# A change to a kernel

A Trainium2 kernel in raw Bass. Each change is traced through the code before it is run; then its result is given, and at the end why.

## The inputs

From the reference program:

~~~python
D_MODEL = 1024
BATCH = 1
SEQ = 1024
DEPTH = 2
CHUNK = 64
N_MIXERS = 3
HEAD_DIM = 64
ROPE_THETA = 10000.0
NORM_EPS = 1e-6
SWA_HEADS = D_MODEL // HEAD_DIM
SWA_KV_HEADS = SWA_HEADS // 8
SWA_GROUP = SWA_HEADS // SWA_KV_HEADS
SWA_WINDOW = 128
SWA_WINDOW_CHUNKS = SWA_WINDOW // CHUNK
SWA_KEYS = SWA_WINDOW_CHUNKS * CHUNK
SWA_Q_WIDTH = SWA_HEADS * HEAD_DIM
SWA_KV_WIDTH = SWA_KV_HEADS * HEAD_DIM
GMLP_BLOCK = 128
GMLP_WIDTH = 2 * D_MODEL
GMLP_GROUPS = 8
GMLP_GROUP_WIDTH = GMLP_WIDTH // GMLP_GROUPS
SB_HEADS = D_MODEL // HEAD_DIM
SB_BLOCK = 128
MLP_HIDDEN = 4 * D_MODEL
N_SWA_LAYERS = (DEPTH + N_MIXERS - 1) // N_MIXERS
N_GMLP_LAYERS = (DEPTH + N_MIXERS - 2) // N_MIXERS
N_SB_LAYERS = (DEPTH + N_MIXERS - 3) // N_MIXERS
MAX_POS_OFFSET = 4096
kernel_name = 'hybrid_chunk_causal_swa_gmlp_stickbreaking_trunk'
~~~

The reference program's inputs, by name, type and shape:

~~~text
x: float32 [1, 1024, 1024]
c: float32 [1, 1024]
positions: int32 [1, 1024]
norm1_gain: float32 [2, 1024]
norm2_gain: float32 [2, 1024]
mod_w: float32 [2, 1024, 6144]
mod_b: float32 [2, 6144]
swa_w_qkv: float32 [1, 1024, 1280]
swa_q_gain: float32 [1, 64]
swa_k_gain: float32 [1, 64]
swa_sinks: float32 [1, 16]
swa_w_o: float32 [1, 1024, 1024]
gmlp_w_uv: float32 [1, 1024, 4096]
gmlp_v_gain: float32 [1, 2048]
gmlp_w_s: float32 [1, 8, 128, 128]
gmlp_s_bias: float32 [1, 8, 128]
gmlp_w_o: float32 [1, 2048, 1024]
sb_w_qkv: float32 [0, 1024, 3072]
sb_w_o: float32 [0, 1024, 1024]
mlp_w1: float32 [2, 1024, 4096]
mlp_w2: float32 [2, 4096, 1024]
~~~

## The kernel

This version passes the check below. Parts that the changes do not touch are left out, as marked.

~~~python
import concourse.bass as bass
from concourse import mybir
from contextlib import ExitStack
D = 1024
S = 1024
P = 128
KC = D // P
HALF = 512
HEADS, KV, HD = 16, 2, 64
GROUP = HEADS // KV
CHUNK = 64
NCH = S // CHUNK
PAD = CHUNK
# ... lines 14 to 17 left out
EPS = 1e-6
MAGIC = 12582912.0
TWO_PI_1 = 6.28125
TWO_PI_2 = 0.0019350051879882812
TWO_PI_3 = 3.019915981956753e-07
# ... lines 23 to 29 stand in the diff
U_MLP = [U_WO + KC, 0]
U_GV = U_MLP[0] + MLP_UNITS
U_GU = U_GV + VCH
U_MLP[1] = U_GU + 2 * 2 * KC
UNITS = U_MLP[1] + MLP_UNITS
SKIPPED = KC * FAST
W_MLP = [U_MLP[0], U_MLP[1] + SKIPPED]
# ... lines 37 to 48 left out
def build(nc, x_in, c_in, pos_in, weights, mod_w, cols, mats, ws_in, bias_in, q_dram, v_dram, out):
# ... lines 50 to 54 left out
    with ctx:
        def sb(name, shape, dt=f32, where=ctx):
            return where.enter_context(nc.sbuf_tensor(name, shape, dt))
        def sem(name):
            return ctx.enter_context(nc.semaphore(name))
        x = sb("x", [P, KC, S])
        w_raw = sb("w_raw", [P, 2, KC, P])
        w_hi = sb("w_hi", [P, 2, KC, P], f32r)
        w_lo = sb("w_lo", [P, 2, KC, P], f32r)
        ident = sb("ident", [P, P])
# ... lines 65 to 77 left out
        h_hi = sb("h_hi", [P, KC, S], f32r)
        h_lo = sb("h_lo", [P, KC, S], f32r)
        with ExitStack() as attn:
            kf = sb("kf", [HD, KV, PAD + S], f32, attn)
            vt = sb("vt", [P, PAD + S], f32, attn)
            v_s = sb("v_s", [P, NCH, P], f32, attn)
            with ExitStack() as rope:
                cos = sb("cos", [P, S], f32, rope)
                sin = sb("sin", [P, S], f32, rope)
                qa = sb("qa", [P, 2, S], f32, rope)
                qb = sb("qb", [P, 2, S], f32, rope)
                oa = sb("oa", [P, 2, S], f32, rope)
                ob = sb("ob", [P, 2, S], f32, rope)
# ... lines 91 to 114 left out
        tmp = sb("tmp", [P, 2, S])
        mod_t = sb("mod_t", [P, 2, S])
        sumsq = mod_t[:, 1, :]
        pp = [ctx.enter_context(nc.psum_tensor(f"pp{i}", [P, S], f32)) for i in range(4)]
# ... lines 119 to 121 left out
        kgain = colt[:, o + 2:o + 3]
        qgain_a, qgain_b = qgain[:, 0:1], qgain[:, 1:2]
# ... lines 124 to 127 left out
        sel_q = colt[:, sink0 + 8:sink0 + 12]
        sel_k = colt[:, sink0 + 12:sink0 + 14]
        raw_in = [sem("raw_in0"), sem("raw_in1")]
        hi_done, lo_done = sem("hi_done"), sem("lo_done")
        gemm = sem("gemm")
        evac = [sem("evac0"), sem("evac1")]
# ... lines 134 to 138 left out
        cexp, angle, trig = sem("cexp"), sem("angle"), sem("trig")
        mt_in = [sem("mt_in0"), sem("mt_in1")]
        mt_used = sem("mt_used")
        mf_used = sem("mf_used")
        mod_mm, mod_done = sem("mod_mm"), sem("mod_done")
        sq_done, ss_done = sem("sq_done"), sem("ss_done")
        half_mm, xa_done = sem("half_mm"), sem("xa_done")
        sqa_done, ssa_done = sem("sqa_done"), sem("ssa_done")
        ss_mm, sd_done, rs_done = sem("ss_mm"), sem("sd_done"), sem("rs_done")
        rb_done, bc_done = sem("rb_done"), sem("bc_done")
# ... lines 149 to 156 stand in the diff
        sc_mm, p_max, p_exp, p_tot = sem("sc_mm"), sem("p_max"), sem("p_exp"), sem("p_tot")
        p_sum, p_norm, p_tr = sem("p_sum"), sem("p_norm"), sem("p_tr")
        p_cp = [sem("p_cp0"), sem("p_cp1")]
        vw, pv_mm, o_hi, o_lo = (sem(n) for n in ("vw", "pv_mm", "o_hi", "o_lo"))
        sinks_in, vw_zero = sem("sinks_in"), sem("vw_zero")
# ... lines 162 to 185 left out
        def columns_of(half):
            return slice(HALF * half, HALF * half + HALF)
# ... lines 188 to 192 left out
        def down_weight(w, t0, t1):
            slot = 1 if t0 < 4 else 0
# ... lines 195 to 205 left out
        def mlp_pair(layer, g, h):
            return g * 4 + (U_MLP[layer] // 2 + 2 * h)
# ... lines 208 to 213 left out
        def _(sp):
            sp.dma_start(cond[:, 0, :], c_in).then_inc(c_ld, 16)
            sp.dma_start(colt[:, :], cols).then_inc(const_in, 16)
            sp.dma_start(ones[:, :], mats[:, 1, :]).then_inc(const_in, 16)
            sp.dma_start(ident[:, :], mats[:, 0, :]).then_inc(const_in, 16)
            sp.dma_start(qa[:, 0, :].bitcast(i32), pos_in).then_inc(pos_s, 16)
            for i in range(4):
                sp.dma_start(x[:, 2 * i:2 * i + 2, :], x_in[:, 2 * i:2 * i + 2, :]).then_inc(x_ld[i], 16)
# ... lines 222 to 228 stand in the diff
                sp.dma_start(w_raw[:, s, :, :], weights[pair * 2 + (s + skip)]).then_inc(raw_in[s], 16)
            def load_down(layer, g, h, q):
                s = 1 - q % 2
                if q < 2:
                    sp.wait_ge(lo_done, mlp_pair(layer, g, h) * 2 + (4 + q))
                else:
                    sp.wait_ge(d_lo, phase(layer, g, h, 4 * DOWN_PAIRS, 4 * (q - 1) + 1))
                sp.dma_start(w_raw[:, s, :, :].rearrange("p (m c) f -> p m c f", m=2),
                             weights[bass.ds(g * 16 + (W_MLP[layer] + KC + 2 * q), 2), :, 4 * h:4 * h + 4, :]
                             .rearrange("m p c f -> p m c f")).then_inc(d_in[s], 16)
            def load_up(layer, g, h, r):
                n = 4 * h + r
                s = r % 2
                pair = g * 4 + (U_MLP[layer] // 2 + n // 2)
                if r == 2:
                    sp.wait_ge(d_lo, phase(layer, g, h, 4 * DOWN_PAIRS, 1))
                elif r == 5:
                    sp.wait_ge(d_lo, phase(layer, g, h, 4 * DOWN_PAIRS, 4 * 3 + 1))
                else:
                    sp.wait_ge(lo_done, pair * 2 + (s - 1))
                sp.dma_start(w_raw[:, s, :, :],
                             weights[g * 16 + (W_MLP[layer] + n + KC * (n // KC))]).then_inc(raw_in[s], 16)
            def load_mlp(layer):
                sp.wait_ge(lo_done, U_MLP[layer] + 1)
                with sp.Fori(0, FAST) as g:
                    for h in range(2):
                        for r in (2, 3, 4):
                            load_up(layer, g, h, r)
                        for q in range(DOWN_PAIRS):
                            load_down(layer, g, h, q)
# ... lines 259 to 280 stand in the diff
                sp.dma_start(qf[:, g, :], q_dram[n, g]).then_inc(qf_in[g], 16)
            sp.wait_ge(q_out, 16 * 8 * 4)
            sp.wait_ge(k_roped, 2)
            for g in range(KV):
                load_q(g, 0, g)
# ... lines 286 to 292 stand in the diff
            with sp.Fori(U_MLP[0] // 2 + 4 * FAST + 1, U_MLP[1] // 2 + 1) as pair:
                for s in range(2):
                    load_block(pair, s, SKIPPED)
            load_mlp(1)
            with sp.Fori(U_MLP[1] // 2 + 4 * FAST + 1, UNITS // 2) as pair:
                for s in range(2):
                    load_block(pair, s, 2 * SKIPPED)
            for n in range(KC):
                sp.wait_ge(evac[n % 2], (UNITS - KC + n) // 2 + 1)
                sp.dma_start(out[n], x[:, n, :]).then_inc(saved, 16)
            sp.wait_ge(saved, 16 * KC)
        @block.gpsimd
        def _(pool):
            def split_lo(pair, s):
                pool.wait_ge(hi_done, pair * 2 + (s + 1))
                nc.gpsimd.tensor_tensor(out=w_lo[:, s, :, :], in0=w_raw[:, s, :, :],
                                        in1=w_hi[:, s, :, :].bitcast(f32), op=ALU.subtract).then_inc(lo_done, 1)
            nc.gpsimd.memset(kf[:, 0, 0:PAD], 0.0).then_inc(pads, 1)
            nc.gpsimd.memset(kf[:, 1, 0:PAD], 0.0).then_inc(d_lo, 1)
            nc.gpsimd.memset(vt[:, 0:PAD], 0.0).then_inc(pads, 1)
# ... lines 313 to 316 left out
            def normalise(t, b):
                pool.wait_ge(p_sum, t + 1)
                nc.gpsimd.tensor_tensor(out=pr[:, b, :, 0:P], in0=pr[:, b, :, 0:P],
                                        in1=small[:, b, 3, :].unsqueeze(2).to_broadcast([P, 4, P]),
                                        op=ALU.mult).then_inc(p_norm, 1)
# ... lines 322 to 324 left out
            def down_sums(layer, g, h, q):
# ... lines 326 to 330 left out
                nc.gpsimd.tensor_tensor(out=s1, in0=a21, in1=a22, op=ALU.add).then_inc(d_sum, 1)
                nc.gpsimd.tensor_tensor(out=s3, in0=a11, in1=a21, op=ALU.subtract).then_inc(d_sum, 1)
                pool.wait_ge(d_sum, base + 1)
                nc.gpsimd.tensor_tensor(out=s2, in0=s1, in1=a11, op=ALU.subtract).then_inc(d_sum, 1)
                pool.wait_ge(d_sum, base + 3)
                nc.gpsimd.tensor_tensor(out=s4, in0=a12, in1=s2, op=ALU.subtract).then_inc(d_sum, 1)
                pool.wait_ge(d_sum, base + 4)
            def down_low(layer, g, h, q, part):
                pool.wait_ge(d_hi, phase(layer, g, h, 4 * DOWN_PAIRS, 4 * q + part + 1))
                nc.gpsimd.tensor_tensor(out=down_target(w_lo, part), in0=down_source(part, q),
                                        in1=down_target(w_hi, part).bitcast(f32), op=ALU.subtract).then_inc(d_lo, 1)
# ... lines 342 to 365 left out
        def _(act):
            def split_hi(pair, s):
                act.wait_ge(raw_in[s], pair * 16 + 16)
                if not static(pair) or pair:
                    act.wait_ge(gemm, pair * 2 + (s - 1))
                nc.scalar.activation(w_hi[:, s, :, :], w_raw[:, s, :, :], ACT.Copy).then_inc(hi_done, 1)
            def load_mod(q, slot):
                if not static(q) or q >= 2:
                    act.wait_ge(mt_used, q - 1)
                late = 0 if static(q) and q < RING_MLP else 2 * KC
                act.dma_start(mod_t[:, slot, :], mod_w[q + (2 * KC + late)]).then_inc(mt_in[slot], 16)
            def square(k, s):
                nc.scalar.activation(tmp[:, s, :], x[:, bass.ds(k, 1), :].rearrange("p a s -> p (a s)"),
                                     ACT.Square).then_inc(sq_done, 1)
            def deviations(n, half):
                act.wait_ge(ss_mm, 2 * n + half + 1)
                nc.scalar.activation(root[:, 4 * half:4 * half + 4], pp[2][:, HALF * half:HALF * half + 4], ACT.Sqrt,
                                     bias=eps, scale=1.0 / D).then_inc(sd_done, 1)
# ... lines 384 to 390 left out
            def closing(pair, n):
                def square_half(s, half):
                    act.wait_ge(*((evac[s], pair + 1) if half else (xa_done, 2 * n - 1 + s)))
                    nc.scalar.activation(tmp[:, s, columns_of(half)], x[:, KC - 2 + s, columns_of(half)],
                                         ACT.Square).then_inc(sq_done if half else sqa_done, 1)
# ... lines 396 to 404 left out
                act.wait_ge(gemm, pair * 2 + 1)
# ... lines 406 to 409 left out
                act.wait_ge(gemm, pair * 2 + 2)
# ... lines 411 to 417 left out
                with act.Fori(0, KC // 2) as i:
# ... lines 419 to 421 left out
            nc.scalar.activation(cond[:, 1, :], cond[:, 0, :], ACT.Exp, scale=-1.0).then_inc(cexp, 1)
# ... lines 423 to 426 left out
                    act.wait_ge(ss_done, k - 1)
                square(k, k % 2)
            act.wait_ge(const_in, 48)
            for half in range(2):
                deviations(0, half)
# ... lines 432 to 500 stand in the diff
                act.wait_ge(p_max, t + 1)
                if not static(t) or t >= 4:
                    act.wait_ge(p_tr, t - 3)
                for r in range(4):
                    ins = nc.scalar.activation(pr[:, b, r, lo:], sc[:, r // 2, r % 2, lo:], ACT.Exp,
                                               bias=small[:, b, 0, r:r + 1])
                ins.then_inc(p_exp, 1)
            def probs_copy(t, n):
# ... lines 509 to 511 left out
                nc.scalar.activation(pt[:, 1, :], pp[1][:, HALF:], ACT.Copy).then_inc(p_cp[1], 1)
            def out_high(n, e):
                act.wait_ge(pv_mm, n * 2 + 2)
                nc.scalar.activation(h_hi[:, :, bass.ds(n * CHUNK, CHUNK)],
                                     pp[2][:, HALF * e:HALF * e + HALF].rearrange("p (h t) -> p h t", t=CHUNK),
                                     ACT.Copy).then_inc(o_hi, 1)
            def window(n, e):
                if not static(n) or n >= 2:
                    act.wait_ge(pv_mm, n * 2 - 2)
                nc.scalar.activation(v_w[:, e, :].rearrange("p (g c) -> p g c", g=2)[:, :, 0:HD],
                                     v_s[:, bass.ds(n, 1), :].rearrange("p a (g c) -> p (a g) c", g=KV),
                                     ACT.Copy).then_inc(vw, 1)
# ... lines 524 to 533 left out
            act.wait_ge(v_cp, 4)
# ... lines 535 to 543 left out
            def residual(pair0, first=0, count=4, split=True, squares=True):
                with act.Fori(first, first + count) as i:
                    for s in range(2):
                        if split:
                            act.wait_ge(gemm, (i + pair0) * 2 + (s + 1))
                            split_hi(i + (pair0 + 1), s)
                        if squares:
                            act.wait_ge(evac[s], i + (pair0 + 1))
# ... lines 552 to 558 left out
            def down_high(layer, g, h, q, part):
# ... lines 560 to 565 left out
                else:
                    act.wait_ge(gemm, mlp_pair(layer, g, h) * 2 + (4 if part < 2 else 5))
                nc.scalar.activation(down_target(w_hi, part), down_source(part, q), ACT.Copy).then_inc(d_hi, 1)
            def up_relu(layer, g, h, r):
                s = r % 2
                act.wait_ge(gemm, mlp_pair(layer, g, h) * 2 + (r + 1))
                src = pp[3] if r == 0 else pp[1 - s]
                nc.scalar.activation(tmp[:, s, :], src[:, :], ACT.Relu).then_inc(relu, 1)
            def quad_high(layer, g, h, i, first, last):
                nc.scalar.activation(c_hi[:, i, first:last, :], c_f[:, i, first:last, :],
                                     ACT.Copy).then_inc(c_high, 1)
# ... lines 577 to 579 left out
            def odd_high(layer, g, h, i):
                act.wait_ge(c_quad, pair_of(layer, g, h, i) * 2 + 2)
                act.wait_ge(evac[1], mlp_pair(layer, g, h) + (i + 1))
# ... lines 583 to 587 left out
            def mlp(layer):
# ... lines 589 to 594 left out
                with act.Fori(0, FAST) as g:
                    for h in range(2):
# ... lines 597 to 603 left out
                        act.wait_ge(gemm, pair * 2 + 2)
# ... lines 605 to 726 left out
        def _(dve):
            chain = [0]
            def own(ins):
                chain[0] += 1
                ins.then_inc(dv, 1)
                dve.wait_ge(dv, chain[0])
# ... lines 733 to 787 left out
            def closing(pair, n, gate):
                def residual_half(s, half):
                    dve.wait_ge(*((gemm, pair * 2 + s + 1) if half else (half_mm, 2 * n - 1 + s)))
                    xn = x[:, KC - 2 + s, columns_of(half)]
                    V.scalar_tensor_tensor(out=xn, in0=pp[s][:, columns_of(half)], scalar=mod[:, gate, KC - 2 + s:KC - 1 + s],
                                           in1=xn, op0=ALU.mult, op1=ALU.add).then_inc(evac[s] if half else xa_done, 1)
                def add_half(s, half):
# ... lines 795 to 797 left out
                    V.tensor_tensor(out=sumsq[:, columns_of(half)], in0=sumsq[:, columns_of(half)],
                                    in1=tmp[:, s, columns_of(half)], op=ALU.add).then_inc(ss_done if half else ssa_done, 1)
                def scaled(k, s, half):
                    if not static(k) or k >= 2:
                        dve.wait_ge(h_done, k + (split_count(n, half, 0) - 2))
                    V.scalar_tensor_tensor(out=tmp[:, s, columns_of(half)],
                                           in0=x[:, bass.ds(k, 1), columns_of(half)].rearrange("p a s -> p (a s)"),
                                           scalar=amp[:, n, bass.ds(k, 1)], in1=pp[2][:, columns_of(half)],
                                           op0=ALU.mult, op1=ALU.mult).then_inc(t_done, 1)
                def low(k, s, half):
                    dve.wait_ge(nh_done, k + split_count(n, half, 0))
                    h_k = h_hi[:, bass.ds(k, 1), columns_of(half)].rearrange("p a s -> p (a s)")
                    V.scalar_tensor_tensor(out=h_lo[:, bass.ds(k, 1), columns_of(half)].rearrange("p a s -> p (a s)"),
                                           in0=tmp[:, s, columns_of(half)], scalar=mod[:, 3 * n, bass.ds(k, 1)],
                                           in1=h_k.bitcast(f32), op0=ALU.add, op1=ALU.subtract).then_inc(h_done, 1)
# ... lines 813 to 853 left out
            for part in range(2):
                acc = mod_acc[:, :] if part == 0 else tmp[:, 0, :]
                for k in range(KC):
# ... lines 857 to 860 left out
                    if k == 0:
                        V.tensor_scalar(acc, mod_first[:, q, :], cond[:, 2, 0:1], None, ALU.mult).then_inc(mf_used, 1)
                    else:
                        V.scalar_tensor_tensor(out=acc, in0=mod_first[:, q, :], scalar=cond[:, 2, k:k + 1],
                                               in1=acc, op0=ALU.mult, op1=ALU.add).then_inc(mf_used, 1)
# ... lines 866 to 868 left out
            for part in range(2):
                dve.wait_ge(mod_mm, part + 1)
                V.tensor_reduce(out=col_sum[:, :], in_=pp[3][:, :].rearrange("p (k c) -> p k c", c=P), axis=X,
                                op=ALU.add).then_inc(col_summed, 1)
                dve.wait_ge(col_summed, part + 1)
                V.tensor_tensor(out=mod[:, part, :], in0=col_sum[:, :], in1=mod_b(part), op=ALU.add).then_inc(mod_done, 1)
# ... lines 875 to 877 left out
            own(V.tensor_scalar(sin[:, :], cos[:, :], inv_freq, None, ALU.mult))
            own(V.tensor_scalar(cos[:, :], sin[:, :], 1.0 / TWO_PI, MAGIC, ALU.mult, ALU.add))
            own(V.tensor_scalar(cos[:, :], cos[:, :], MAGIC, None, ALU.subtract))
            for part in (TWO_PI_1, TWO_PI_2, TWO_PI_3):
                own(V.scalar_tensor_tensor(out=sin[:, :], in0=cos[:, :], scalar=-part, in1=sin[:, :],
                                           op0=ALU.mult, op1=ALU.add))
            own(V.tensor_scalar(sin[:, :], sin[:, :], -PI, PI, ALU.max, ALU.min))
            own(V.scalar_tensor_tensor(out=cos[:, :], in0=sin[:, :], scalar=-1.0, in1=sin[:, :],
                                       op0=ALU.mult, op1=ALU.max))
            V.tensor_scalar(cos[:, :], cos[:, :], -1.0, PI / 2, ALU.mult, ALU.add).then_inc(angle, 1)
            mod_q = [0]
            def mods(count):
                for _ in range(count):
# ... lines 891 to 936 stand in the diff
                if not static(t) or t >= 4:
                    dve.wait_ge(p_norm, t - 3)
                V.tensor_reduce(out=small[:, b, 2, :], in_=pr[:, b, :, :], axis=X, op=ALU.add).then_inc(p_tot, 1)
                dve.wait_ge(p_tot, t + 1)
                V.reciprocal(small[:, b, 3, :], small[:, b, 2, :]).then_inc(p_sum, 1)
            def maxima(t, b):
                lo = PAD if static(t) and t < 2 else 0
# ... lines 944 to 949 left out
            def probs_copy(t, n):
# ... lines 951 to 953 left out
                V.tensor_copy(pt[:, 0, :], pp[1][:, 0:HALF]).then_inc(p_cp[0], 1)
            def out_low(n, e):
                cs = bass.ds(n * CHUNK, CHUNK)
                dve.wait_ge(o_hi, n + 1)
                V.tensor_tensor(out=h_lo[:, :, cs],
                                in0=pp[2][:, HALF * e:HALF * e + HALF].rearrange("p (h t) -> p h t", t=CHUNK),
                                in1=h_hi[:, :, cs].bitcast(f32), op=ALU.subtract).then_inc(o_lo, 1)
# ... lines 961 to 968 left out
                if b % 2 and (not static(t) or t >= 5):
                    out_low(m * 2 + ((b - 1) // 2 - 2), ((b - 1) // 2) % 2)
            dve.wait_ge(evac[0], U_WO // 2)
            dve.wait_ge(v_cp, 4)
            for g in range(KV):
                V.tensor_copy(score_tile(g)[:, :, :, P:P + 1],
                              colt[:, sink0 + 4 * g:sink0 + 4 * g + 4].rearrange("p (a b k) -> p a b k", a=2, b=2)).then_inc(sinks_in, 1)
            dve.wait_ge(sinks_in, 2)
            dve.wait_ge(q_out, 16 * 8 * 4)
            dve.wait_ge(kf_in, 16 * 4)
            V.memset(v_w[:, :, :], 0.0).then_inc(vw_zero, 1)
            for m in range(2):
                for b in range(4):
                    step(m, b)
            with dve.Fori(2, NCH // 2 - 1) as m:
                for b in range(4):
                    step(m, b)
            for b in range(8):
                step(NCH // 2 - 1, b)
            def residual(pair0, n0, gate, first=0, count=4, late=None, zeroed=None, squares=True):
                with dve.Fori(first, first + count) as i:
                    for s in range(2):
# ... lines 991 to 997 left out
                        dve.wait_ge(gemm, (i + pair0) * 2 + (s + 1))
                        V.scalar_tensor_tensor(out=xn, in0=pp[s][:, :], scalar=mod[:, gate, bass.ds(i * 2 + s, 1)],
                                               in1=xn, op0=ALU.mult, op1=ALU.add).then_inc(evac[s], 1)
# ... lines 1001 to 1010 left out
            def quad(layer, g, h, r, half, out, counter):
                s = r % 2
                src = pp[3] if r == 0 else pp[1 - s]
                V.scalar_tensor_tensor(out=out, in0=src[:, columns_of(half)], scalar=0.0, in1=tmp[:, s, columns_of(half)],
                                       op0=ALU.max, op1=ALU.mult).then_inc(counter, 1)
            def f32_of(i, c):
                return c_f[:, i, c, :]
            def diff(i, out, a, b):
                V.tensor_tensor(out=f32_of(i, out), in0=a, in1=b, op=ALU.subtract).then_inc(c_diff, 1)
            def quad_low(layer, g, h, i, event, first, last):
                dve.wait_ge(c_high, pair_of(layer, g, h, i) * 4 + event)
                V.tensor_tensor(out=c_lo[:, i, first:last, :], in0=c_f[:, i, first:last, :],
                                in1=c_hi[:, i, first:last, :].bitcast(f32), op=ALU.subtract).then_inc(c_low, 1)
            def even_unit(layer, g, h, i):
# ... lines 1025 to 1029 left out
                dve.wait_ge(evac[0], mlp_pair(layer, g, h) + (i + 1))
# ... lines 1031 to 1033 left out
            def odd_unit(layer, g, h, i):
# ... lines 1035 to 1038 left out
                dve.wait_ge(evac[1], mlp_pair(layer, g, h) + (i + 1))
# ... lines 1040 to 1049 left out
            def down_evacuate(layer, g, h, q):
                banks = (pp[q % 2][:, 0:HALF], pp[q % 2][:, HALF:], pp[2][:, columns_of(q % 2)])
                for t in range(PRODUCTS):
# ... lines 1053 to 1057 left out
                    V.scalar_tensor_tensor(out=xn, in0=banks[BANK[t]], scalar=mod[:, 6 * layer + GATE2, 2 * q + m:2 * q + m + 1],
                                           in1=xn, op0=ALU.mult, op1=ALU.add).then_inc(d_ev, 1)
            def mlp(layer):
# ... lines 1061 to 1078 left out
                def up(i, s, tile):
# ... lines 1080 to 1083 left out
                    V.scalar_tensor_tensor(out=tmp[:, s, :], in0=tile[:, :], scalar=0.0, in1=tmp[:, s, :],
                                           op0=ALU.max, op1=ALU.mult).then_inc(evac[s], 1)
# ... lines 1086 to 1165 left out
        def _(pe):
            T = nc.tensor
            def ready(pair, s):
                pe.wait_ge(lo_done, pair * 2 + (s + 1))
                if not static(pair) or pair:
                    pe.wait_ge(evac[s], pair)
# ... lines 1172 to 1180 left out
            def unit(pair, s, hi, lo, chunk_ready=None, hooks=None, tile=None):
                ready(pair, s)
                for k in range(KC):
                    if chunk_ready:
                        pe.wait_ge(chunk_ready[0], chunk_ready[1] + k)
                    last = products(s, k, hi, lo, tile=tile)
                    if hooks and k in hooks:
                        hooks[k]()
                last.then_inc(gemm, 1)
            def normed_pair(pair):
                ready(pair, 0)
                ready(pair, 1)
                for k in range(KC + LAG):
                    if k < KC:
                        pe.wait_ge(h_done, k + 1)
                        last = products(0, k, h_hi, h_lo)
                        if k == KC - 1:
                            last.then_inc(gemm, 1)
                    if k >= LAG:
                        last = products(1, k - LAG, h_hi, h_lo)
                last.then_inc(gemm, 1)
            def closing_pair(pair, hi, lo, n, columns=None):
                for half in range(2):
                    for s in range(2):
# ... lines 1205 to 1214 left out
                        last.then_inc(gemm if half else half_mm, 1)
            def opening_pair(pair, n, tiles=(None, None)):
# ... lines 1217 to 1220 left out
                for half in range(2):
                    for k in range(KC + LAG):
                        if half == 0 and k == LAG:
                            ready(pair, 1)
                            if tiles[1] is not None:
                                pe.wait_ge(evac[0], pair)
                        if k < KC:
                            pe.wait_ge(h_done, split_count(n, half, k))
                            last = products(0, k, h_hi, h_lo, (half,), tiles[0])
                            if half and k == KC - 1:
                                last.then_inc(gemm, 1)
# ... lines 1232 to 1237 left out
                last.then_inc(gemm, 1)
            def mod_columns(part, counter, count, acc=None, tile=None):
                pe.wait_ge(counter, count)
                if part is not None:
                    pe.wait_ge(mod_done, part)
                acc = mod_acc[:, :] if acc is None else acc
                for k in range(KC):
                    last = T.transpose((pp[3] if tile is None else tile)[:, P * k:P * k + P], acc[:, P * k:P * k + P],
                                       ident[:, :])
                last.then_inc(mod_mm, 1)
            def token_sums(heads, select, counter):
                for b in range(KC):
                    last = T.matmul(pp[2][:, heads * b:heads * b + heads], tmp[:, 0, P * b:P * b + P], select,
                                    start=True, stop=True)
                last.then_inc(counter, 1)
# ... lines 1253 to 1256 left out
            def token_squares(n, half):
                pe.wait_ge(*((ss_done, squares(n)) if half or not n else (ssa_done, 2 * n)))
                for b in range(4):
                    last = T.matmul(pp[2][:, HALF * half + b:HALF * half + b + 1],
                                    sumsq[:, HALF * half + P * b:HALF * half + P * b + P], ones[:, 0:1],
                                    start=True, stop=True)
                last.then_inc(ss_mm, 1)
            def spread_norm(n, half):
                pe.wait_ge(rb_done, 2 * n + half + 1)
                for b in range(4 * half, 4 * half + 4):
                    last = T.transpose(pp[2][:, P * b:P * b + P], mod_t[:, 0, P * b:P * b + P], ident[:, :])
                last.then_inc(bc_done, 1)
            pe.wait_ge(const_in, 48)
            for half in range(2):
                token_squares(0, half)
            mod_columns(0, mf_used, KC)
# ... lines 1273 to 1309 stand in the diff
                    pe.wait_ge(p_exp, t - 1)
                for r in range(4):
                    last = T.matmul(score_tile(g)[:, r // 2, r % 2, 0:P], qf[:, g, P * r:P * r + P],
                                    kf[:, g, bass.ds(n * CHUNK, P)], start=True, stop=True)
                last.then_inc(sc_mm, 1)
            def turn(t, n, b):
                g = b % 2
                pe.wait_ge(p_norm, t + 1)
                if not static(n) or n:
                    pe.wait_ge(p_cp[g], n)
                for r in range(4):
                    last = T.transpose(pp[1][:, HALF * g + P * r:HALF * g + P * r + P], pr[:, b, r, 0:P], ident[:, :])
                last.then_inc(p_tr, 1)
            def mix(n, g, e):
# ... lines 1324 to 1328 left out
                T.matmul(pp[2][:, HALF * e:HALF * e + HALF], v_w[:, e, P * g:P * g + P], pt[:, g, :],
                         start=g == 0, stop=g == 1).then_inc(pv_mm, 1)
            def step(m, b):
                t = m * 4 + b
                if not static(t) or t + 1 < 2 * NCH:
                    scores(t + 1, m * 2 + (b + 1) // 2, (b + 1) % 2)
                if not static(t) or 3 <= t < 2 * NCH + 3:
                    mix(m * 2 + ((b + 1) // 2 - 2), (b + 1) % 2, ((b + 1) // 2) % 2)
                if not static(t) or 2 <= t < 2 * NCH + 2:
                    turn(t - 2, m * 2 + (b // 2 - 1), (b + 2) % 4)
# ... lines 1339 to 1345 stand in the diff
                    step(m, b)
            with pe.Fori(2, NCH // 2 - 1) as m:
                for b in range(4):
                    step(m, b)
            for b in range(7):
                step(NCH // 2 - 1, b)
            pe.wait_ge(o_lo, NCH)
            for late in range(2):
                with pe.Fori(U_WO // 2 + 2 * late, U_WO // 2 + 2 * late + 1) as pair:
                    for s in range(2):
                        unit(pair, s, h_hi, h_lo)
                if late == 0:
                    unit(U_WO // 2 + 1, 0, h_hi, h_lo)
                    unit(U_WO // 2 + 1, 1, h_hi, h_lo, hooks={5: lambda: mod_columns(4, mf_used, 3 * KC)})
            closing_pair(U_WO // 2 + 3, h_hi, h_lo, 1, lambda: mod_columns(5, mf_used, 4 * KC))
# ... lines 1361 to 1375 left out
            def down_products(layer, g, h, q):
                banks = (pp[q % 2][:, 0:HALF], pp[q % 2][:, HALF:], pp[2][:, columns_of(q % 2)])
                for t in range(PRODUCTS):
# ... lines 1379 to 1383 left out
                    if t == 0 and q < 2:
                        pe.wait_ge(evac[1 - q], mlp_pair(layer, g, h) + 2)
# ... lines 1386 to 1391 left out
                    for i in range(2):
                        slot, k = (1, 2 * t + i) if t < 4 else (0, 2 * (t - 4) + i)
# ... lines 1394 to 1398 left out
            def mlp(layer):
# ... lines 1400 to 1404 left out
                with pe.Fori(0, FAST) as g:
                    for h in range(2):
# ... lines 1407 to 1409 left out
                        unit(pair + 2, 0, h_hi, h_lo, tile=pp[3],
                             hooks={5: lambda: gate_columns(g)} if h and layer == 0 else None)
# ... lines 1412 to 1421 left out
            def v_turn(c, s, pair):
                pe.wait_ge(evac[s], pair + 1)
# ... lines 1424 to 1454 left out
            for kb in range(2):
# ... lines 1456 to 1460 left out
                with pe.Fori(1, 4) as i:
                    for s in range(2):
                        unit(kb * KC + i + U_GU // 2, s, h_hi, h_lo,
                             hooks={4: lambda: blend(kb * KC + i * 2 + (s - 1), 1 - s, kb, i + (s - 1))})
                hid_units(kb * KC + (U_GU // 2 + 4), kb * KC + HID_G, close=3 if kb else None,
                          hooks={2: lambda: blend(kb * KC + 7, 1, kb, 3)})
            mlp(1)
def kernel(x, c, positions, norm1_gain, norm2_gain, mod_w, mod_b, swa_w_qkv, swa_q_gain, swa_k_gain,
# ... lines 1469 to 1498 left out
    kgain = np.concatenate([f["kg"][0][:HD // 2]] * 2 + [f["kg"][0][HD // 2:]] * 2)
# ... lines 1500 to 1528 left out
~~~

## The check

Each version is built for the chip and then run in the instruction-level simulator with its race detector on. The run must end, and the outputs must be finite and agree with the reference within bounds. A version can fail by a data race, a semaphore race, a deadlock, NaN or inf, wrong values, a read of memory that it has not written, or a refusal by the build. The simulator fills memory that was never written with NaN and refuses most reads of bytes that still belong to an earlier tile. The race detector takes semaphore waits and drains, with what follows from them, as order. Queue order serves between TensorE's matmuls and transposes, except in the row-tile case below; on another engine it does not order a compute instruction's write after an earlier compute instruction's read, whatever the distance. It also counts as data races, when nothing orders them, two engines on one PSUM bank and 32-partition quadrant, reads included; two matmuls from different row tiles of one tiling mode into one bank and quadrant; and two Pool instructions in which different Q7 cores both read or both write the same 16 partitions, the cores being counted from each operand's start partition. A wait on an engine's compute instruction covers its earlier compute instructions. Most reads of SBUF or PSUM bytes last written under another tensor's name are refused, padding included.

## Change 1, to the kernel above

~~~diff
--- before.py
+++ after.py
@@ -23,7 +23,7 @@
 PI = 3.1415925
 TWO_PI = 6.283185307179586
 LAG = 3
-U_Q, U_K, U_V = 0, KC, KC + 1
+U_K, U_Q, U_V = 0, 1, KC + 1
 U_WO = KC + 2
 FAST = MLP_GROUPS - 1
 MLP_UNITS = KC * FAST + 2 * KC
@@ -149,8 +149,8 @@
         t_done, nh_done, h_done = sem("t_done"), sem("nh_done"), sem("h_done")
         q_sq, q_sum, q_ss, q_sd = sem("q_sq"), sem("q_sum"), sem("q_ss"), sem("q_sd")
         q_rc, q_rb, q_bc, q_cs = sem("q_rc"), sem("q_rb"), sem("q_bc"), sem("q_cs")
-        k_normed, k_swap, k_roped, kf_in = sem("k_normed"), sem("k_swap"), sem("k_roped"), sem("kf_in")
-        q_roped, q_out = sem("q_roped"), sem("q_out")
+        k_swap, k_roped, kf_in = sem("k_swap"), sem("k_roped"), sem("kf_in")
+        q_roped, q_out, q_turned = sem("q_roped"), sem("q_out"), sem("q_turned")
         pads = sem("pads")
         v_tr, v_cp = sem("v_tr"), sem("v_cp")
         qf_in = [sem("qf_in0"), sem("qf_in1")]
@@ -222,7 +222,7 @@
             for q in range(2 * KC):
                 if q == KC:
                     for s in range(2):
-                        sp.dma_start(w_raw[:, s, :, :], weights[s]).then_inc(raw_in[s], 16)
+                        sp.dma_start(w_raw[:, s, :, :], weights[(KC, 0)[s]]).then_inc(raw_in[s], 16)
                 sp.dma_start(mod_first[:, q, :], mod_w[q]).then_inc(mf_in[q], 16)
             def load_block(pair, s, skip=0):
                 sp.wait_ge(lo_done, pair * 2 + (s - 1))
@@ -259,22 +259,23 @@
                         load_up(layer, g, h, 5)
                 sp.wait_ge(d_lo, phase(layer, FAST, 0, 4 * DOWN_PAIRS, 1))
             def save_q(j):
-                sp.wait_ge(q_roped, j + 1)
+                sp.wait_ge(q_cs, 2 * j + 2)
                 for i in range(4):
                     head = 4 * (j % 2) + i
                     for part, src in ((0, oa), (1, ob)):
                         sp.dma_start(q_dram[:, j // 2, 32 * part:32 * part + 32, head, :].rearrange("n d t -> d n t"),
-                                     src[32 * i:32 * i + 32, j % 2, :].rearrange("d (n t) -> d n t", t=CHUNK)).then_inc(q_out, 16)
-            with sp.Fori(1, 3) as pair:
+                                     src[32 * i:32 * i + 32, 1 - j % 2, :].rearrange("d (n t) -> d n t", t=CHUNK)).then_inc(q_out, 16)
+            with sp.Fori(1, 4) as pair:
                 for s in range(2):
-                    load_block(pair, s)
-            for j in range(3):
-                save_q(j)
-                for s in range(2):
-                    load_block(3 + j, s)
-            load_block(6, 0)
+                    load_block(pair, s, -1)
+            save_q(0)
+            load_block(4, 0, -1)
+            load_block(4, 1)
+            save_q(1)
+            for s in range(2):
+                load_block(5, s)
+            save_q(2)
             save_q(3)
-            load_block(6, 1)
             def load_q(t, n, g):
                 if not static(t) or t >= 2:
                     sp.wait_ge(sc_mm, t - 1)
@@ -286,7 +287,7 @@
             with sp.Fori(1, NCH) as n:
                 for g in range(KV):
                     load_q(n * 2 + g, n, g)
-            with sp.Fori(7, U_MLP[0] // 2 + 1) as pair:
+            with sp.Fori(6, U_MLP[0] // 2 + 1) as pair:
                 for s in range(2):
                     load_block(pair, s)
             load_mlp(0)
@@ -432,69 +433,70 @@
             split_hi(0, 0)
             split_hi(0, 1)
             norm(0)
-            def head_roots(j, heads):
-                act.wait_ge(q_ss, j + 1)
+            def head_roots(c, heads):
+                act.wait_ge(q_ss, c + 1)
                 nc.scalar.activation(root[:, 0:heads * KC], pp[2][:, 0:heads * KC], ACT.Sqrt,
                                      bias=eps, scale=1.0 / HD).then_inc(q_sd, 1)
-                act.wait_ge(q_rc, j + 1)
+                act.wait_ge(q_rc, c + 1)
                 spread = tmp[:, 1, :].rearrange("p (b r h d) -> p b r h d", b=KC, h=heads, d=HD // 2)
                 for r in range(4 // heads):
                     ins = nc.scalar.activation(spread[:, :, r, :, :],
                                                inv[:, 0:heads * KC].rearrange("p (b h) -> p b h", h=heads)
                                                .unsqueeze(3).to_broadcast([P, KC, heads, HD // 2]), ACT.Copy)
                 ins.then_inc(q_rb, 1)
+            def first_half(j):
+                act.wait_ge(gemm, U_Q + 2 * j + 1)
+                if j >= 2:
+                    act.wait_ge(q_turned, j - 1)
+                nc.scalar.activation(qa[:, 1 - j % 2, :], pp[1][:, :], ACT.Copy).then_inc(evac[1], 1)
+                split_hi(j + 1, 1)
+                act.wait_ge(evac[1], j + 1)
+                nc.scalar.activation(tmp[:, 0, :], qa[:, 1 - j % 2, :], ACT.Square).then_inc(q_sq, 1)
             load_mod(0, 0)
             load_mod(1, 1)
-            for j in range(4):
-                slot = j % 2
-                act.wait_ge(gemm, 2 * j + 1)
-                split_hi(j + 1, 0)
-                if j >= 2:
-                    act.wait_ge(q_roped, j - 1)
-                nc.scalar.activation(qa[:, slot, :], pp[0][:, :], ACT.Copy).then_inc(evac[0], 1)
-                if j:
-                    load_mod(4 * j, 0)
-                load_mod(4 * j + 2, 0) if j == 0 else load_mod(4 * j + 1, 1)
-                act.wait_ge(gemm, 2 * j + 2)
-                split_hi(j + 1, 1)
-                nc.scalar.activation(qb[:, slot, :], pp[1][:, :], ACT.Copy).then_inc(evac[1], 1)
-                if j:
-                    act.wait_ge(q_roped, j)
-                act.wait_ge(evac[0], j + 1)
-                nc.scalar.activation(tmp[:, 0, :], qa[:, slot, :], ACT.Square).then_inc(q_sq, 1)
-                act.wait_ge(evac[1], j + 1)
-                nc.scalar.activation(tmp[:, 1, :], qb[:, slot, :], ACT.Square).then_inc(q_sq, 1)
-                load_mod(4 * j + 3, 1) if j == 0 else load_mod(4 * j + 2, 0)
-                if j == 0:
-                    act.wait_ge(angle, 1)
-                    nc.scalar.activation(cos[:, :], cos[:, :], ACT.Sin).then_inc(trig, 1)
-                    nc.scalar.activation(sin[:, :], sin[:, :], ACT.Sin).then_inc(trig, 1)
-                head_roots(j, 4)
-                if j:
-                    load_mod(4 * j + 3, 1)
             act.wait_ge(gemm, U_K + 1)
-            act.wait_ge(q_roped, 3)
-            nc.scalar.activation(qa[:, 0, :], pp[0][:, :], ACT.Copy).then_inc(evac[0], 1)
-            act.wait_ge(q_roped, 4)
-            act.wait_ge(evac[0], U_K // 2 + 1)
-            nc.scalar.activation(tmp[:, 0, :], qa[:, 0, :], ACT.Square).then_inc(q_sq, 1)
-            split_hi(5, 0)
-            head_roots(4, KV)
-            act.wait_ge(k_normed, 1)
+            nc.scalar.activation(tmp[:, 0, :], pp[0][:, :], ACT.Square).then_inc(q_sq, 1)
+            nc.scalar.activation(qa[:, 0, :], pp[0][:, :], ACT.Copy, scale=kgain).then_inc(evac[0], 1)
+            split_hi(1, 0)
+            act.wait_ge(evac[0], 1)
             act.dma_start(qb[0:64, 0, :], qa[64:128, 0, :]).then_inc(k_swap, 16)
             act.dma_start(qb[64:128, 0, :], qa[0:64, 0, :]).then_inc(k_swap, 16)
+            act.wait_ge(angle, 1)
+            nc.scalar.activation(cos[:, :], cos[:, :], ACT.Sin).then_inc(trig, 1)
+            nc.scalar.activation(sin[:, :], sin[:, :], ACT.Sin).then_inc(trig, 1)
+            head_roots(0, KV)
+            load_mod(2, 0)
+            load_mod(3, 1)
+            first_half(0)
+            for j in range(4):
+                slot = 1 - j % 2
+                act.wait_ge(gemm, U_Q + 2 * j + 2)
+                nc.scalar.activation(qb[:, slot, :], pp[0][:, :], ACT.Copy).then_inc(evac[0], 1)
+                act.wait_ge(q_bc, j + 1)
+                act.wait_ge(evac[0], j + 2)
+                nc.scalar.activation(tmp[:, 1, :], qb[:, slot, :], ACT.Square).then_inc(q_sq, 1)
+                split_hi(j + 2, 0)
+                if j == 0:
+                    act.wait_ge(k_roped, 2)
+                    for g in range(KV):
+                        for part in range(2):
+                            act.dma_start(kf[32 * part:32 * part + 32, g, PAD:],
+                                          oa[64 * part + 32 * g:64 * part + 32 * g + 32, 0, :]).then_inc(kf_in, 16)
+                if j < 3:
+                    load_mod(4 * j + 4, 0)
+                    load_mod(4 * j + 5, 1)
+                head_roots(j + 1, 4)
+                if j < 3:
+                    load_mod(4 * j + 6, 0)
+                    load_mod(4 * j + 7, 1)
+                    first_half(j + 1)
             act.wait_ge(gemm, U_V + 1)
             nc.scalar.activation(vt[:, PAD:], pp[1][:, :], ACT.Copy).then_inc(evac[1], 1)
             split_hi(5, 1)
             for j in range(4):
                 act.wait_ge(v_tr, j + 1)
                 nc.scalar.activation(v_s[:, 4 * j:4 * j + 4, :],
-                                     pp[3][:, 0:HALF].rearrange("p (n c) -> p n c", n=4), ACT.Copy).then_inc(v_cp, 1)
-            act.wait_ge(k_roped, 2)
-            for g in range(KV):
-                for part in range(2):
-                    act.dma_start(kf[32 * part:32 * part + 32, g, PAD:],
-                                  oa[64 * part + 32 * g:64 * part + 32 * g + 32, 0, :]).then_inc(kf_in, 16)
+                                     pp[1][:, columns_of(j % 2)].rearrange("p (n c) -> p n c", n=4), ACT.Copy).then_inc(v_cp, 1)
             def exps(t, b):
                 lo = PAD if static(t) and t < 2 else 0
                 sc = score_tile(b % 2)
@@ -891,46 +893,45 @@
                     q = mod_q[0]
                     mod_step(q, q % KC, q % 2, q // 2 + 1)
                     mod_q[0] += 1
-            def head_reciprocals(j, heads):
-                dve.wait_ge(q_sd, j + 1)
+            def head_reciprocals(c, heads):
+                dve.wait_ge(q_sd, c + 1)
                 V.reciprocal(inv[:, 0:heads * KC], root[:, 0:heads * KC]).then_inc(q_rc, 1)
-                dve.wait_ge(q_bc, j + 1)
+            head_reciprocals(0, KV)
+            mods(2)
+            dve.wait_ge(trig, 2)
+            dve.wait_ge(k_swap, 32)
+            own(V.tensor_tensor(out=oa[:, 0, :], in0=qa[:, 0, :], in1=cos[:, :], op=ALU.mult))
+            own(V.tensor_tensor(out=qb[:, 0, :], in0=qb[:, 0, :], in1=sin[:, :], op=ALU.mult))
+            for r, op in ((slice(0, 64), ALU.subtract), (slice(64, 128), ALU.add)):
+                own(V.tensor_tensor(out=oa[r, 0, :], in0=oa[r, 0, :], in1=qb[r, 0, :], op=op))
+            dve.wait_ge(q_bc, 1)
+            V.tensor_tensor(out=oa[:, 0, :], in0=oa[:, 0, :], in1=pp[2][:, :], op=ALU.mult).then_inc(k_roped, 2)
+            mods(2)
             for j in range(4):
-                slot = j % 2
-                if j == 2:
+                slot = 1 - j % 2
+                a, b, c, d = (t[:, slot, :] for t in (qa, qb, oa, ob))
+                def turn(out, src, gain, by):
+                    own(V.scalar_tensor_tensor(out=out, in0=src, scalar=gain, in1=by, op0=ALU.mult, op1=ALU.mult))
+                dve.wait_ge(q_sq, 2 * j + 3)
+                V.tensor_tensor(out=tmp[:, 0, :], in0=tmp[:, 0, :], in1=tmp[:, 1, :], op=ALU.add).then_inc(q_sum, 1)
+                dve.wait_ge(*((kf_in, 16 * 4) if j == 1 else (q_out, 16 * 8 * max(j - 1, 0))))
+                turn(c, a, qgain_a, cos[:, :])
+                turn(d, b, qgain_b, sin[:, :])
+                own(V.tensor_tensor(out=c, in0=c, in1=d, op=ALU.subtract))
+                head_reciprocals(j + 1, 4)
+                turn(d, b, qgain_b, cos[:, :])
+                turn(a, a, qgain_a, sin[:, :])
+                V.tensor_tensor(out=d, in0=d, in1=a, op=ALU.add).then_inc(q_turned, 1)
+                if j == 1:
                     mod_part(2)
-                mods(2)
-                dve.wait_ge(q_sq, 2 * (j + 1))
-                V.tensor_tensor(out=tmp[:, 0, :], in0=tmp[:, 0, :], in1=tmp[:, 1, :], op=ALU.add).then_inc(q_sum, 1)
-                mods(1)
-                head_reciprocals(j, 4)
-                if j == 0:
-                    dve.wait_ge(trig, 2)
-                V.tensor_tensor(out=tmp[:, 0, :], in0=cos[:, :], in1=pp[2][:, :], op=ALU.mult).then_inc(q_cs, 1)
-                V.tensor_tensor(out=tmp[:, 1, :], in0=sin[:, :], in1=pp[2][:, :], op=ALU.mult).then_inc(q_cs, 1)
-                dve.wait_ge(q_cs, 2 * j + 2)
-                if j >= 2:
-                    dve.wait_ge(q_out, 16 * 8 * (j - 1))
-                def turn(dst, src, gain, by):
-                    own(V.scalar_tensor_tensor(out=dst[:, slot, :], in0=src[:, slot, :], scalar=gain, in1=tmp[:, by, :],
-                                               op0=ALU.mult, op1=ALU.mult))
-                turn(oa, qa, qgain_a, 0)
-                turn(ob, qb, qgain_b, 1)
-                own(V.tensor_tensor(out=oa[:, slot, :], in0=oa[:, slot, :], in1=ob[:, slot, :], op=ALU.subtract))
-                turn(qb, qb, qgain_b, 0)
-                turn(qa, qa, qgain_a, 1)
-                V.tensor_tensor(out=ob[:, slot, :], in0=qb[:, slot, :], in1=qa[:, slot, :], op=ALU.add).then_inc(q_roped, 1)
-                mods(1)
-            head_reciprocals(4, KV)
-            V.scalar_tensor_tensor(out=qa[:, 0, :], in0=qa[:, 0, :], scalar=kgain, in1=pp[2][:, :],
-                                   op0=ALU.mult, op1=ALU.mult).then_inc(k_normed, 1)
-            dve.wait_ge(k_normed, 1)
-            own(V.tensor_tensor(out=tmp[:, 0, :], in0=qa[:, 0, :], in1=cos[:, :], op=ALU.mult))
-            dve.wait_ge(q_out, 16 * 8 * 3)
-            dve.wait_ge(k_swap, 32)
-            own(V.tensor_tensor(out=tmp[:, 1, :], in0=qb[:, 0, :], in1=sin[:, :], op=ALU.mult))
-            for r, op in ((slice(0, 64), ALU.subtract), (slice(64, 128), ALU.add)):
-                V.tensor_tensor(out=oa[r, 0, :], in0=tmp[r, 0, :], in1=tmp[r, 1, :], op=op).then_inc(k_roped, 1)
+                if j < 3:
+                    mods(2)
+                dve.wait_ge(q_turned, j + 1)
+                dve.wait_ge(q_bc, j + 2)
+                V.tensor_tensor(out=c, in0=c, in1=pp[2][:, :], op=ALU.mult).then_inc(q_cs, 1)
+                V.tensor_tensor(out=d, in0=d, in1=pp[2][:, :], op=ALU.mult).then_inc(q_cs, 1)
+                if j < 3:
+                    mods(2)
             mod_part(3)
             def sums(t, b):
                 dve.wait_ge(p_exp, t + 1)
@@ -1273,37 +1274,43 @@
             for half in range(2):
                 spread_norm(0, half)
             mod_columns(1, mf_used, 2 * KC, tmp[:, 0, :])
-            def head_squares(j):
-                if j == 4:
-                    pe.wait_ge(q_sq, 9)
+            def head_squares(c):
+                if c == 0:
+                    pe.wait_ge(q_sq, 1)
                 else:
-                    pe.wait_ge(q_sum, j + 1)
-                if j:
-                    pe.wait_ge(q_cs, 2 * j)
-                token_sums(*((KV, sel_k) if j == 4 else (4, sel_q)), q_ss)
-            def head_spread(j):
-                pe.wait_ge(q_rb, j + 1)
+                    pe.wait_ge(q_sum, c)
+                if c == 1:
+                    pe.wait_ge(k_roped, 2)
+                elif c:
+                    pe.wait_ge(q_cs, 2 * (c - 1))
+                token_sums(*((4, sel_q) if c else (KV, sel_k)), q_ss)
+            def head_spread(c):
+                pe.wait_ge(q_rb, c + 1)
                 spread(q_bc)
             normed_pair(0)
+            unit(1, 0, h_hi, h_lo, hooks={3: lambda: head_squares(0)})
+            unit(1, 1, h_hi, h_lo, hooks={1: lambda: head_spread(0), 4: lambda: head_squares(1)})
             for j in range(3):
-                unit(1 + j, 0, h_hi, h_lo, hooks={3: lambda: head_squares(j), 6: lambda: head_spread(j)})
-                unit(1 + j, 1, h_hi, h_lo)
-                if j == 1:
-                    mod_columns(2, mt_used, KC)
-            unit(4, 0, h_hi, h_lo, hooks={3: lambda: head_squares(3), 6: lambda: head_spread(3)})
-            unit(4, 1, h_hi, h_lo, hooks={4: lambda: head_squares(4), 7: lambda: head_spread(4)})
+                unit(2 + j, 0, h_hi, h_lo, hooks={2: lambda: head_spread(j + 1)})
+                hooks = {4: lambda: head_squares(j + 2)}
+                if j == 0:
+                    hooks[2] = lambda: mod_columns(2, mt_used, KC)
+                if j == 2:
+                    hooks[2] = lambda: mod_columns(3, mt_used, 2 * KC)
+                unit(2 + j, 1, h_hi, h_lo, hooks=hooks)
+            head_spread(4)
             pe.wait_ge(evac[1], U_V // 2 + 1)
             pe.wait_ge(pads, 2)
             pe.wait_ge(d_lo, 1)
             for j in range(4):
-                if j:
-                    pe.wait_ge(v_cp, j)
+                if j >= 2:
+                    pe.wait_ge(v_cp, j - 1)
                 for r in range(4):
                     n = 4 * j + r
-                    last = T.transpose(pp[3][:, P * r:P * r + P], vt[:, CHUNK * n:CHUNK * n + P], ident[:, :])
+                    last = T.transpose(pp[1][:, HALF * (j % 2) + P * r:HALF * (j % 2) + P * r + P],
+                                       vt[:, CHUNK * n:CHUNK * n + P], ident[:, :])
                 last.then_inc(v_tr, 1)
             pe.wait_ge(v_cp, 4)
-            mod_columns(3, mt_used, 2 * KC)
             def scores(t, n, g):
                 pe.wait_ge(qf_in[g], n * 16 + 16)
                 if not static(t) or t >= 2:
@@ -1339,7 +1346,6 @@
             pe.wait_ge(kf_in, 16 * 4)
             pe.wait_ge(sinks_in, 2)
             pe.wait_ge(evac[1], U_WO // 2)
-            pe.wait_ge(q_cs, 8)
             scores(0, 0, 0)
             for m in range(2):
                 for b in range(4):
~~~

### Trace

1. Hunks in order.
- Constants: K becomes unit 0, Q units 1..8; V stays 9 and WO 10.
- Semaphores: `k_normed` goes, `q_turned` comes.
- SP: first weights are `weights[(KC, 0)[s]]`; `load_block` takes skip -1; `save_q` waits on `q_cs` and reads slot `1 - j % 2`; the tail Fori starts at pair 6.
- ACT: K is evacuated first, then `first_half(j)` and the second halves; `kf` DMAs move early; V transposes are read from pp[1].
- DVE: K is rotated first and scaled by pp[2] last; Q likewise; mods are regrouped.
- PE: hooks are rearranged, V transposes go to pp[1], `mod_columns(3)` goes into unit(4,1), and the `q_cs` 8 wait is dropped.

2. Does each unit get its weight? DRAM order follows the old units: Q 0..7, K 8, V 9, WO 10. Initial slots get 8 and 0. Pairs 1..3 with skip -1 load 1..6 for units 2..7. `load_block(4, 0, -1)` loads 7 and `load_block(4, 1)` loads 9. Pair 5 loads 10 and 11, and the Fori resumes at 6. All units match. Whether the host packing uses U_K or U_Q is in lines left out.

3. PSUM and evac counts. Q unit 1+2j is in slot 1, pair j, pp[1]; unit 2+2j is in slot 0, pair j+1, pp[0]. `first_half(j)` waits gemm 2j+2, and the second half waits 2j+3. evac[0] is 1 for K, then 2..5; evac[1] is 1..4, then 5 for V. `ready` needs evac[s] >= pair, which fits. `split_hi` order is (1,0),(1,1),(2,0)...(4,1),(5,0),(5,1), so `hi_done` stays in unit order.

4. Is K on pp[0] free before unit(1,0)? Square and the scaled Copy both read pp[0]; evac[0] is on the later one, and a wait covers earlier ones. The Copy's `scale=kgain` is a [P,1] fp32 pointer, a form the Trainium skill gives for ACTIVATE. ACT waited `const_in` 48 before it.

5. K chain. Square into tmp[:, 0] gives q_sq 1; `head_squares(0)` gives q_ss 1; roots give q_sd; DVE reciprocal gives q_rc; the spread gives q_rb; `head_spread(0)` in unit(1,1), k=1, gives q_bc 1. Unit(1,1) needs evac[1] 1 from `first_half(0)`, behind `load_mod(2)` and `load_mod(3)`, which need mt_used 1 and 2; DVE's `mods(2)` precedes its q_bc wait. No cycle.

6. K arithmetic. The squares are ungained, the gain is applied before the swap, and `inv` is the same for both halves of a head. Rotation therefore commutes with the multiply by pp[2]. The swap DMA waits evac[0] 1; DVE waits k_swap 32. `own` closes each in-place step of the rotation. `.then_inc(k_roped, 2)` raises the count at once to the 2 that ACT, PE and SP wait for. The skill states increments of 1 for compute semaphores. Would 2 be refused? No printed line shows a refusal; this remains a small doubt.

7. tmp reuse. `first_half(j+1)` writes tmp[:, 0] after `head_roots(j+1)` waited q_ss j+2, so PE has read the old sums. The second half writes tmp[:, 1] after q_bc j+1, so spread j has been read. `head_roots(j+1)` rewrites tmp[:, 1] after q_ss, which follows DVE's q_sum read. q_sq at trip j is 2j+3: 3, 5, 7, 9, matching DVE's wait.

8. pp[2] reuse. `head_squares(1)` waits k_roped 2, the last K read. `head_squares(c)` waits q_cs 2(c-1): 2, 4, 6, the two multiplies of trip c-2. Each spread waits q_rb, which follows ACT's read. The first write to pp[2] follows h_done 8 in `normed_pair`.

9. qa, qb, oa, ob slots. Trip 0 uses slot 1, trip 1 slot 0. Trip 1 overwrites K's qa[:, 0] and qb[:, 0]: ACT waited `k_roped` 2 in trip 0. Trips 2 and 3 wait q_turned 1 and 2 before qa; q_turned follows the `own` reads of qb too. oa[:, 0] is still being read by the `kf` DMAs when trip 1 wants it: `(kf_in, 16 * 4) if j == 1` closes that. K's copy over the position bytes in qa[:, 0] relies on DVE having read them; that conversion is in lines left out.

10. oa and ob at trips 2 and 3: the waits are q_out 128 and 256. Could `save_q(1)` increments fill the 128? `save_q(1)` starts at q_cs 4, before DVE's trip-2 wait, so its DMAs may overlap `save_q(0)`; the skill warns about sharing one semaphore. The removed text had `q_out >= 128` at j=2 with `save_q(1)` started by q_roped 2, the same overlap on the same SP queue. That version passes the check, so this pattern is not newly flagged, though the strict hazard exists.

11. Mods: 4 before the loop, then 4 in each of trips 0..2, total 16. ACT loads 0..3, then 4j+4..4j+7, also 16. `load_mod(4j+4)` and `(4j+5)` need mt_used 4j+3 and 4j+4, from the `mods(2)` before trip j; 4j+6 and 4j+7 need 4j+5 and 4j+6, from the `mods(2)` before the q_bc wait. Part 2 is complete after trip 0; `mod_part(2)` runs in trip 1 before mod 8 overwrites mod_acc, and `mod_columns(2)` sits in unit(2,1), k=2.

12. Deadlock, middle and last trips. Unit(2,1) k=2 waits mt_used 8; DVE needs q_bc 2, from unit(2,0) k=2, earlier on PE. Unit(4,1) k=2 waits mt_used 16; DVE needs q_bc 4 from unit(4,0). Unit(4,1) k=4 waits q_sum 4; q_sq 9 needs gemm 9, unit(4,0). `head_reciprocals(4)` follows q_out 256; `save_q(1)` needs q_cs 4 and lo_done 8 before it, both reached. ACT's `split_hi(4,0)` needs the load behind `save_q(0)`, q_cs 2. `split_hi(5,0)` needs the load behind `save_q(1)`. No cycle appears.

13. V on pp[1]. PE waits evac[1] 5 before transposing. Trips j=0 and 1 use separate halves, which are separate 2 KiB banks; j=2 waits v_cp 1 and j=3 waits v_cp 2, the copies of those same halves. `pe.wait_ge(v_cp, 4)` precedes `turn`'s writes.

14. Removed waits. PE's `q_cs` 8 guarded pp[2] before `mix`; `sinks_in` 2 comes from DVE after its q_cs instructions and covers them. SP's `load_q` waits q_out 512, which follows q_cs 8 and so every rope read. `mod_columns(3)` on pp[3] waits mod_done 3; `mod_part(3)` reads it on DVE before the sinks.

15. Python details. The hook lambdas run within their own iteration, so `j` is right. Waiting for `q_out` 0 at trip 0 passes at once. `head_spread(c)` and `q_bc` counts end at 5, matching `j + 2` at j=3.

16. Weighing. No fault follows from the printed lines. The riskiest new access is trip 1's write of oa[:, 0] against the `kf` DMAs, closed by the kf_in 64 wait. Residual risks are the increment of 2, host packing and the position read. The forecast is a pass.

Verdict before the run: it passes the check (chance of passing: 82 in 100).

### Result

The version failed with a semaphore race.

~~~text
SemaphoreRace: DVE (I-3947) waits for semaphore $166 q_out >= 128, which can be met by SP (I-103) (incremented it to 16), SP (I-104) (incremented it to 32), SP (I-105) (incremented it to 48), SP (I-106) (incremented it to 64), SP (I-107) (incremented it to 80), SP (I-108) (incremented it to 96), SP (I-109) (incremented it to 112), SP (I-110) (incremented it to 128) and also by SP (I-109) (incremented it to 112), SP (I-110) (incremented it to 128), SP (I-116) (incremented it to 144), SP (I-117) (incremented it to 160), SP (I-118) (incremented it to 176), SP (I-119) (incremented it to 192), SP (I-120) (incremented it to 208), SP (I-121) (incremented it to 224): on hardware the wait may pass after either.
~~~

## Trying a fix

Step 10 found this and dismissed it: I-103 to I-110 are `save_q(0)`, I-116 to I-121 belong to `save_q(1)`, and DVE's trip-2 `q_out` wait for 128 accepts a mixture. Trip 3's 256 has the same slip with `save_q(2)`. Gating each later save on earlier ones mends both.

~~~diff
--- before.py
+++ after.py
@@ -261,4 +261,6 @@
             def save_q(j):
                 sp.wait_ge(q_cs, 2 * j + 2)
+                if j:
+                    sp.wait_ge(q_out, 16 * 8 * j)
                 for i in range(4):
                     head = 4 * (j % 2) + i
~~~

Before `save_q(j)` issues, SP now sees all 128 * j earlier counts, so its increments are ordered after those that DVE's 128 and 256 count. The totals stay 512. The new waits depend only on DMAs already issued, so they close no cycle with the weight loads behind them. What remains is a second fault hidden by this one, in the reordered K and V paths or in left-out lines. Chance of passing: 80 in 100.

The patched version passed the check.

The run confirms that both `q_out` thresholds now pass and that no further fault shows; it was not run on a chip. No run tested trip 3's 256 alone. The patch cures the fault but over-orders: `save_q(3)` needs `q_cs` 8, after DVE's wait for 256, so its wait for 384 is surplus. Given up is the overlap between successive saves, with SP and the loads queued behind them held meanwhile.

## Why change 1 failed

A DMA's increment that a wait does not count is, beside DMA increments that it does count and that no other wait has already proved complete to the waiting engine, safe only when ordered after the wait or after the increments it counts; the check's message shows neither held. Before the change, `q_sq` 6 followed `split_hi(3, 0)` and `split_hi(3, 1)`, whose `raw_in` loads were queued behind `save_q(0)`, so its completion was very likely implied. The Trainium skill's DMA page warns of shared semaphores; a chip could store corrupted Q, depending on timing.

The trace in hindsight. Step 10 raised exactly this hazard, then closed it with "That version passes the check, so this pattern is not newly flagged". It assumed that the same semaphore and issue order meant the same protection, and compared only the `q_out` threshold and what starts `save_q(1)`. The printed code showed the difference. In the removed loop both `split_hi(j + 1, ...)` calls precede the second Square, and `load_block(3 + j, s)` follows `save_q(j)`. In the new loop, `q_sq` 7 reaches back only to `split_hi(3, 1)`, whose load precedes `save_q(0)`; `load_block(4, 0, -1)` comes after it, and `split_hi(4, 0)` follows the Square.

Step 16 then left the hazard out of its residual risks and wrongly found that no fault follows from the printed lines. The increment of 2 on `k_roped`, doubted in step 6, is kept in the patched version, which passes.

To carry over. When a change moves work around a DMA semaphore shared by several in-flight batches, find which other wait already proved the earlier batch complete, such as one on the completion of a load queued behind it on the rings of the same DMA engines, and check that the wait still comes first. If none does, and the next batch is not itself held until after the wait or until the earlier batch is complete, the threshold can be met by the next batch's increments.
